# A change to a kernel

A Trainium2 kernel in Tile for eight cores. Each change is traced through the code before it is run; then its result is given, and at the end why.

## The inputs

From the reference program:

~~~python
D_MODEL = 1024
BATCH = 1
SEQ = 256
DEPTH = 2
N_RET_HEADS = 4
RET_QK_DIM = D_MODEL // N_RET_HEADS
RET_V_DIM = 2 * RET_QK_DIM
RET_QK_TOTAL = N_RET_HEADS * RET_QK_DIM
RET_V_TOTAL = N_RET_HEADS * RET_V_DIM
RET_IN_WIDTH = 2 * RET_QK_TOTAL + 2 * RET_V_TOTAL
RET_CHUNK = 128
ROPE_BASE = 10000.0
POOL_WINDOWS = (2, 4, 8, 16)
POOL_GROUPS = len(POOL_WINDOWS)
POOL_GROUP_WIDTH = D_MODEL // POOL_GROUPS
D_FF = ((8 * D_MODEL // 3 + 255) // 256) * 256
N_EXPERTS = 8
TOP_K = 2
D_FF_EXPERT = 7 * D_MODEL // 2
MOE_BLOCK = 256
N_MOD = 6
EPS = 1e-6
N_A = (DEPTH + 1) // 2
N_B = DEPTH // 2
kernel_name = 'hybrid_retention_pool_moe_adaln'
_drawn_inputs = setup_float32
def setup_float32(seed: int = 0) -> dict:
    key = jax.random.key(0)
    ks = jax.random.split(key, 24)
    f32 = jnp.float32
    nrm = lambda k, shape, s: jax.random.normal(k, shape, f32) * s
    D = D_MODEL
    return {
        'x': nrm(ks[0], (BATCH, SEQ, D), 1.0),
        'c': nrm(ks[1], (BATCH, D), 1.0),
        'ada_w': nrm(ks[2], (DEPTH, D, N_MOD * D), 0.5 * D ** -0.5),
        'ada_b': nrm(ks[3], (DEPTH, N_MOD * D), 0.01),
        'norm_gain': 1.0 + nrm(ks[4], (DEPTH, 2, D), 0.05),
        'ret_w_in': nrm(ks[5], (N_A, D, RET_IN_WIDTH), D ** -0.5),
        'ret_gn_gain': 1.0 + nrm(ks[6], (N_A, RET_V_TOTAL), 0.05),
        'ret_w_out': nrm(ks[7], (N_A, RET_V_TOTAL, D), RET_V_TOTAL ** -0.5),
        'ffn_w_gate': nrm(ks[8], (N_A, D, D_FF), D ** -0.5),
        'ffn_w_up': nrm(ks[9], (N_A, D, D_FF), D ** -0.5),
        'ffn_w_down': nrm(ks[10], (N_A, D_FF, D), D_FF ** -0.5),
        'pool_w': nrm(ks[11], (N_B, POOL_GROUPS, POOL_GROUP_WIDTH, POOL_GROUP_WIDTH), POOL_GROUP_WIDTH ** -0.5),
        'pool_b': nrm(ks[12], (N_B, POOL_GROUPS, POOL_GROUP_WIDTH), 0.01),
        'pool_scale': 1.0 + nrm(ks[13], (N_B, D), 0.1),
        'moe_router': nrm(ks[14], (N_B, D, N_EXPERTS), D ** -0.5),
        'moe_w_gate': nrm(ks[15], (N_B, N_EXPERTS, D, D_FF_EXPERT), D ** -0.5),
        'moe_w_up': nrm(ks[16], (N_B, N_EXPERTS, D, D_FF_EXPERT), D ** -0.5),
        'moe_w_down': nrm(ks[17], (N_B, N_EXPERTS, D_FF_EXPERT, D), D_FF_EXPERT ** -0.5),
        'final_norm_gain': 1.0 + nrm(ks[18], (D,), 0.05),
    }
def setup_float32(seed=0):
    import zlib
    import numpy as np
    out = dict(_drawn_inputs(seed))
    spreads = {}
    factors = {'ada_b': 3.062, 'ret_gn_gain': 5.315, 'pool_b': 23.048, 'pool_scale': 2.676}
    for name, (base, spread) in spreads.items():
        noise = np.random.default_rng([zlib.crc32(name.encode()), seed]).standard_normal(out[name].shape)
        drawn = base * np.exp(spread * noise) if base else spread * noise
        out[name] = __import__('jax').numpy.asarray(drawn.astype(out[name].dtype))
    for name, factor in factors.items():
        out[name] = (out[name] * factor).astype(out[name].dtype)
    return out
def setup_inputs():
    return {k: jnp.asarray(v).astype(jnp.bfloat16) for k, v in setup_float32(0).items()}
~~~

## The kernel

This version passes the check below. Parts that the changes do not touch are left out, as marked.

~~~python
import numpy as np
import ml_dtypes
import concourse.bass as bass
from concourse import mybir
from concourse.replica_groups import get_cc_xor_peer_info
A8 = ("core_a", "core_b", "hbm")
BF = mybir.dt.bfloat16
F32 = mybir.dt.float32
ALU = mybir.AluOpType
ACT = mybir.ActivationFunctionType
AX = mybir.AxisListType
G8 = [list(range(8))]
EPS = 1e-6
def input_shard_spec():
    return {
        "ret_gn_gain": (None, A8),
        "ret_w_out": (None, A8, None),
        "ffn_w_gate": (None, None, A8),
        "ffn_w_up": (None, None, A8),
        "ffn_w_down": (None, A8, None),
        "pool_w": (None, ("core_a", "core_b"), None, "hbm"),
        "pool_b": (None, ("core_a", "core_b"), "hbm"),
# ... lines 23 to 28 left out
def _consts():
    bf = ml_dtypes.bfloat16
    half = 128
# ... lines 32 to 34 left out
    ident = np.eye(128)
    lstrict = np.triu(np.ones((128, 128)), 1)
    iota = np.tile(np.arange(240)[None, :], (128, 1))
    sel = np.full((128, 4), -1.0)
    for p in range(128):
        sel[p, 0] = 112 + 4 * (p % 16)
        sel[p, 1 + (p // 16) % 2] = 64 + 4 * (p % 16) + (p // 16) // 2
    qsum = np.zeros((128, 128))
# ... lines 43 to 53 left out
        lg = np.log1p(-(2.0 ** (-5.0 - h)))
# ... lines 55 to 66 left out
    f = lambda a: np.ascontiguousarray(a.astype(bf))
    return dict(a=f(shared_a), b=f(shared_b), c=f(shared_c), dec=f(dec), band=f(band),
                oh=np.ascontiguousarray(oh.astype(np.float32)))
def kernel(tc, ins, outs):
    E = mybir.EngineType
    with tc.manual_schedule(engines={E.PE, E.Activation, E.DVE, E.Pool, E.SP}):
        _kernel(tc, ins, outs)
def _kernel(tc, ins, outs):
    nc = tc.nc
    E = mybir.EngineType
    C = _consts()
    T = {k: nc.inline_tensor(v, name="cst_" + k) for k, v in C.items()}
    SYNC = mybir.DependencyInfo(mybir.DependencyClass.Sync, mybir.DependencyReason.DATA)
    with (tc.sbuf_pool(name="main", bufs=1) as P, tc.sbuf_pool(name="wts", bufs=18) as W,
          tc.psum_pool(name="ps", bufs=5) as PS):
        def blk():
            return W.tile([128, 4096], BF, tag="w8", name="w8")
        held, turn = [], [0]
        def bank(dtype=F32):
            if held:
                assert dtype == F32
                turn[0] += 1
                return held[turn[0] % len(held)]
            return PS.tile([128, 512 if dtype == F32 else 1024], dtype, tag="b", name="bk")
        def mm(out, l, r, start, stop):
            nc.tensor.matmul(out, lhsT=l, rhs=r, start=start, stop=stop)
        def tl(shape, dt, name, tag=None, bufs=None):
            if tag is None:
                return P.tile(shape, dt, name=name)
            return P.tile(shape, dt, tag=tag, bufs=bufs, name=name)
        def t1(shape, dt, name):
            return tl(shape, dt, name, "t1", 10)
        def t2(shape, dt, name):
            return tl(shape, dt, name, "t2", 4)
        def th(shape, dt, name):
            return tl(shape, dt, name, "thb", 6)
        V, A, G = nc.vector, nc.scalar, nc.gpsimd
        c8 = tl([8, 128], BF, "c8")
        A.dma_start(out=c8[:], in_=ins["c"].rearrange("o (a f) -> (o a) f", a=8))
        ident = tl([128, 128], BF, "ident")
        A.dma_start(out=ident[:], in_=T["a"][:, :])
        rows = tl([128, 128], BF, "rows")
        G.dma_start(out=rows[0:96], in_=ins["ada_b"].rearrange("l (m f) -> (l m) f", f=128))
        G.dma_start(out=rows[96:128], in_=ins["norm_gain"].rearrange("l j (s f) -> (l j s) f", f=128))
        stream = []
        lim = [4 * 256]
        def sload(out, in_):
            i = nc.sync.dma_start(out=out, in_=in_)
            kb = 2 * int(np.prod(out.shape)) // 1024
            stream.append((i, kb))
            tot = 0
            for n in range(len(stream) - 1, -1, -1):
                tot += stream[n][1]
                if tot > lim[0] and n < len(stream) - 1:
                    tc.add_manual_dep(i.ins, stream[n][0].ins.name, SYNC, reason="stream depth")
                    break
            return i
        def part_(t, o, n, **kw):
            v = t[:, o:o + n]
            return v.rearrange("p (a f) -> p a f", **kw) if kw else v
        def kload(dst, src, pieces):
            n = dst.shape[1]
            st = n // pieces
            for i in range(pieces):
                sload(dst[:, i * st:(i + 1) * st], src[:, i * st:(i + 1) * st])
        adv = [ins["ada_w"][l].rearrange("(kc p) f -> p kc f", p=128) for l in range(2)]
        BX = blk()
# ... lines 134 to 156 left out
        BB = blk()
        aB = part_(BB, 0, 4096, a=8)
        kload(aB, adv[0][:, :, bass.ds(pid * 512 + 2048, 512)], 4)
        BC, BD = blk(), blk()
# ... lines 161 to 188 left out
        lstrict, qsum, iota240, sel = cc_[:, 0:128], cc_[:, 128:256], cc_[:, 256:496], cc_[:, 496:500]
        iota = iota240[:, 0:128]
        zsel = tl([128, 240], BF, "zsel")
        x3w = tl([128, 2, 192], BF, "x3w")
        qsf = tl([128, 128], F32, "qsf")
        WG = ins["moe_w_gate"][0, 0].rearrange("(kc p) f -> p kc f", p=128)
        WU = ins["moe_w_up"][0, 0].rearrange("(kc p) f -> p kc f", p=128)
        WD = ins["moe_w_down"][0, 0].rearrange("(b p) f -> p b f", p=128)
        NG = 7
        moe_w = []
        def load_moe(g):
            if g < NG - 1:
                moe_w.append(tuple(part_(blk(), 0, 4096, a=a) for a in (8, 8, 4)))
            tg, tu, td = moe_w[g]
            if g < 3:
                kload(tg, WG[:, :, g * 512:g * 512 + 512], 8)
                kload(tu, WU[:, :, g * 512:g * 512 + 512], 8)
                for b in range(4):
                    for h in range(2):
                        sload(td[:, b, h * 512:h * 512 + 512], WD[:, g * 4 + b, h * 512:h * 512 + 512])
            else:
                kload(tg, WG[:, :, g * 512:g * 512 + 512], 4)
                kload(tu, WU[:, :, g * 512:g * 512 + 512], 4)
                if g < NG - 1:
                    kload(td, WD[:, g * 4:g * 4 + 4, :], 4)
                else:
                    for b in (0, 2):
                        sload(td[:, b:b + 2, 0:512], WD[:, g * 4 + b:g * 4 + b + 2, 0:512])
                    for q in (2, 3):
                        sload(td[:, :, q * 256:q * 256 + 256], WD[:, g * 4:g * 4 + 4, q * 256:q * 256 + 256])
# ... lines 219 to 221 left out
        G.dma_start(out=rows2[0:2], in_=ins["ret_gn_gain"].rearrange("o (b f) -> (o b) f", b=2))
        G.dma_start(out=rows2[2:3], in_=ins["pool_b"].rearrange("o g f -> (o g) f"))
        G.dma_start(out=rows2[3:4], in_=ins["pool_scale"][:, :])
        zz = tl([128, 512], BF, "zz")
        V.memset(zz[:], 0.0)
        ones = tl([128, 128], BF, "ones")
# ... lines 228 to 234 left out
        by = [PS.tile([128, 512], F32, tag=f"by{i}", bufs=1, name=f"by{i}") for i in range(3)]
        wm = by[2]
        def warm(n):
            for _ in range(n):
                mm(wm[:], zz[:, 0:128], zz[:], True, True)
        def table(f):
            A.activation(dmy[:], epst[:], f)
        def exchange(items, sems=1):
            outs_ = [it[0] for it in items]
            with tc.collective(replica_groups=G8, shared_outs=outs_, sems=sems) as cc:
                tot = [0] * sems
                dst = [[] for _ in range(sems)]
                for it in items:
                    d, s_, kind, pat = it[:4]
                    k = it[4] if len(it) > 4 else 0
                    tot[k] += cc.remote_dma_broadcast_einops(d, s_, remote_sem=cc.sems[k], **{kind: pat})
                    dst[k].append(d)
                for k in range(sems):
                    cc.wait_inc(cc.sems[k], tot[k], acquire=dst[k])
# ... lines 254 to 261 left out
        V.tensor_copy(out=ccol[:], in_=tp[:, 0:8])
# ... lines 263 to 265 left out
        V.tensor_copy(out=cols[:, 0:128], in_=tp2[:, 0:128])
# ... lines 267 to 270 left out
        def mod_mm(ws, name):
            pm = bank()
            i = 0
            for w in ws:
                for b in range(w.shape[2] // 128):
                    for kc in range(8):
                        mm(pm[:, i:i + 1], w[:, kc, b * 128:b * 128 + 128], ccol[:, kc:kc + 1], kc == 0, kc == 7)
                    i += 1
            t = tl([128, i], F32, name)
            V.tensor_copy(out=t[:], in_=pm[:, 0:i])
            r = tl([128, 8, i], F32, name + "r")
            return t, r
        def mod_finish(r, c0, n):
            V.tensor_add(out=modf[:, c0:c0 + 8 * n], in0=r[:].rearrange("p r j -> p (r j)"), in1=cols[:, c0:c0 + 8 * n])
            m0, m1 = c0 // 8, c0 // 8 + n
            V.tensor_copy(out=own[:, m0:m1], in_=mods[:, m0:m1, bass.ds(pidv, 1)].rearrange("p m o -> p (m o)"))
        def acol(l, m, gi, name):
            a = tl([128, 8], F32, name)
            V.scalar_tensor_tensor(out=a[:], in0=mods[:, l * 6 + m], scalar=1.0,
                                   in1=cols[:, 96 + gi * 8:104 + gi * 8], op0=ALU.add, op1=ALU.mult)
            return a
        def pick(a, name):
            o = tl([128, 1], F32, name)
            V.tensor_copy(out=o[:], in_=a[:, bass.ds(pidv, 1)])
            return o
        pidg = nc.gpsimd.partition_id()
        G.tensor_copy(out=xin[:], in_=xf[:, :, bass.ds(pidg * 128, 128)])
# ... lines 298 to 301 left out
        V.scalar_tensor_tensor(out=sqx[:, 0, 512:1024], in0=xf[:, 0, 512:1024], scalar=1.0, in1=xf[:, 0, 512:1024], op0=ALU.mult, op1=ALU.mult,
                               accum_out=ssh[:, 0:1])
        A.activation(sqx[:, 1, 0:512], xf[:, 1, 0:512], ACT.Square, accum_out=ssq[:, 1:2])
        V.scalar_tensor_tensor(out=sqx[:, 1, 512:1024], in0=xf[:, 1, 512:1024], scalar=1.0, in1=xf[:, 1, 512:1024], op0=ALU.mult, op1=ALU.mult,
                               accum_out=ssh[:, 1:2])
        V.tensor_add(out=ssq[:], in0=ssq[:], in1=ssh[:])
# ... lines 308 to 322 left out
        for kc in range(8):
# ... lines 324 to 352 left out
        def vg(c, o):
            for kc in range(8):
                mm(bv[c][:, o:o + 256], hn[:, kc, c * 128:c * 128 + 128], wvg[:, kc, o:o + 256], kc == 0, kc == 7)
            if o:
                A.activation(sg[:, c], bv[c][:, 256:512], ACT.Silu)
            else:
                V.tensor_copy(out=vs[:, c], in_=bv[c][:, 0:256])
# ... lines 360 to 367 left out
        V.tensor_mul(out=pt[:, 0:256], in0=bs[:, 0:256], in1=dec[:, 0:256])
        V.tensor_mul(out=pt[:, 256:384], in0=bs[:, 256:384], in1=dec[:, 256:384])
# ... lines 370 to 387 left out
        V.tensor_copy(out=cols[:, 128:132], in_=tpx[:, 0:4])
# ... lines 389 to 392 left out
        V.tensor_copy(out=x0[:], in_=tp3[:, 0:256])
        warm(9)
        gsu = tl([128, 4], F32, "gsu")
        V.tensor_add(out=gsu[:], in0=gsr[:, bass.ds(slot0, 1), :].rearrange("p o f -> p (o f)"),
                     in1=gsr[:, bass.ds(slot0 + 1, 1), :].rearrange("p o f -> p (o f)"))
        gm2 = tl([128, 2], F32, "gm2")
        V.scalar_tensor_tensor(out=gm2[:], in0=gsu[:, 0:2], scalar=1.0 / 512 / 512, in1=gsu[:, 0:2], op0=ALU.mult, op1=ALU.mult)
        gva = tl([128, 2], F32, "gva")
        V.scalar_tensor_tensor(out=gva[:], in0=gsu[:, 2:4], scalar=1.0 / 512, in1=gm2[:], op0=ALU.mult, op1=ALU.subtract)
        V.tensor_scalar(out=gva[:], in0=gva[:], scalar1=0.0, scalar2=None, op0=ALU.max)
# ... lines 403 to 405 left out
        V.scalar_tensor_tensor(out=gnb[:], in0=gsu[:, 0:2], scalar=-1.0 / 512, in1=grs[:], op0=ALU.mult, op1=ALU.mult)
        on = t1([128, 2, 256], BF, "on")
# ... lines 408 to 410 left out
        V.tensor_scalar(out=on[:, 0], in0=bo[0][:, 0:256], scalar1=grs[:, 0:1], scalar2=gnb[:, 0:1], op0=ALU.mult, op1=ALU.add)
# ... lines 412 to 416 left out
        V.tensor_scalar(out=y[:, 0], in0=by_[0][:, 0:256], scalar1=cols[:, 128:129], scalar2=None, op0=ALU.mult)
# ... lines 418 to 422 left out
        V.tensor_scalar(out=x0a[:], in0=x0[:], scalar1=a2o[:], scalar2=None, op0=ALU.mult)
        ga2 = tl([128, 1], F32, "ga2")
        V.tensor_mul(out=ga2[:], in0=own[:, 2:3], in1=a2o[:])
        ub1 = tl([128, 258], BF, "ub1")
        V.tensor_copy(out=ub1[:, 256:258], in_=own[:, 3:4].broadcast_to([128, 2]))
        def proj_rs(chunks, tag, extra=[], sems=1, mid=None):
            part = tl([128, 8, 256], BF, "pa" + tag, "part", 1)
            rec = tl([128, 8, 256], BF, "re" + tag, "rec", 1)
            n = len(chunks)
            def seg(bb, b, i0, i1):
                for i in range(i0, i1):
                    mm(bb[:, 0:256], chunks[i][0][:, b * 128:b * 128 + 128], chunks[i][1], i == 0, i == n - 1)
# ... lines 435 to 452 left out
        FB = ((0, 128), (128, 128), (256, 96))
        mm1 = {}
        def mid_o():
            mm1["t"] = mod_mm([aC, aD], "mC")
            warm(3)
        bb = proj_rs([(wo[:, 0], y[:, 0]), (wo[:, 1], y[:, 1])], "o", mid=mid_o)
        mC, mCr = mm1["t"]
        def residual_send(bb, g, ga, xo, xa, ub, w, tag, extra=[], pair=False):
            xn = tl([128, 256], F32, "x" + tag, "x", 3)
            warm(5)
# ... lines 463 to 487 left out
        def rstd_cols(sr, tag):
            sm = tl([128, 2], F32, "sm" + tag)
            V.tensor_reduce(out=sm[:], in_=sr[:].rearrange("p r f -> p f r"), axis=AX.X, op=ALU.add)
            rs = tl([128, 2], F32, "rs" + tag)
            A.activation(rs[:], sm[:], ACT.Abs_reciprocal_sqrt, bias=epst[:], scale=1.0 / 1024)
            return rs
        def row_bc(cols_, n, out, eng):
            bb = bank()
            for i in range(n):
                dg = th([128, 128], BF, "dg")
                V.tensor_scalar(out=dg[:], in0=ident[:], scalar1=cols_[:, i:i + 1], scalar2=None, op0=ALU.mult)
                mm(bb[:, i * 128:i * 128 + 128], ones[:], dg[:], True, True)
            eng(out=out, in_=bb[:, 0:n * 128])
# ... lines 501 to 568 left out
        bb = proj_rs([(fd[:, 0], act[:, 0]), (fd[:, 1], act[:, 1]), (fd[0:96, 2], act[0:96, 2])], "f", mid=mid_f)
# ... lines 570 to 572 left out
        V.tensor_scalar(out=x2b[:], in0=x2[:], scalar1=st3["gb"][:], scalar2=None, op0=ALU.add)
# ... lines 574 to 584 left out
        V.tensor_scalar(out=zt[:, 0:128], in0=bz[0][:, 0:128], scalar1=rs3[:, 0:1], scalar2=None, op0=ALU.mult)
# ... lines 586 to 605 left out
        V.tensor_copy(out=stt[:, 0:16], in_=bl[:, 0:16])
        V.tensor_copy(out=utx[:, 2:4], in_=x3t)
        str_ = tl([128, 8, 26], F32, "str_")
        h4 = tl([128, 8, 2, 128], BF, "h4", "hn", 1)
# ... lines 610 to 617 left out
        g2bc = tl([128, 1024], F32, "g2bc", "ur", 1)
# ... lines 619 to 622 left out
        V.tensor_reduce(out=sm[:], in_=str_[:].rearrange("p r f -> p f r"), axis=AX.X, op=ALU.add)
# ... lines 624 to 626 left out
        lg = tl([128, 2, 8], F32, "lg")
        mx = tl([128, 2, 8], F32, "mx")
        for c in range(2):
            V.scalar_tensor_tensor(out=lg[:, c], in0=sm[:, c * 8:c * 8 + 8], scalar=rs4[:, c:c + 1], in1=sm[:, 18:26],
                                   op0=ALU.mult, op1=ALU.add)
        for c in range(2):
            V.max(out=mx[:, c], in_=lg[:, c])
        le = lg[:, :, bass.ds(pidv, 1)].rearrange("p c o -> p (c o)")
        maskb = tl([128, 2], BF, "maskb")
        V.tensor_tensor(out=maskb[:], in0=le, in1=mx[:, :, 1], op=ALU.is_ge)
        bp_ = bank()
        mm(bp_[:, 0:1], lstrict, maskb[:, 0:1], True, True)
        mm(bp_[:, 1:2], lstrict, maskb[:, 1:2], True, False)
        mm(bp_[:, 1:2], ones[:], maskb[:, 0:1], False, True)
        posm = tl([128, 2], F32, "posm")
        big = tl([128, 2], F32, "big")
        V.tensor_scalar(out=big[:], in0=maskb[:], scalar1=-1000.0, scalar2=1000.0, op0=ALU.mult, op1=ALU.add)
        V.tensor_add(out=posm[:], in0=bp_[:, 0:2], in1=big[:])
        Gr = th([128, 2, 128], BF, "Gr")
        for c in range(2):
            V.tensor_scalar(out=Gr[:, c], in0=iota, scalar1=posm[:, c:c + 1], scalar2=rs4[:, c:c + 1],
                            op0=ALU.is_equal, op1=ALU.mult)
        warm(1)
        bh = [bank() for _ in range(4)]
        he = tl([128, 8, 128], BF, "he", "he", 1)
        for r in range(8):
            src = bh[r // 2][:, (r % 2) * 128:(r % 2) * 128 + 128]
            for c in range(2):
                mm(src, h4[:, r, c, :], Gr[:, c], c == 0, c == 1)
        for r in (0, 2, 1, 3, 4, 6, 5, 7):
            src = bh[r // 2][:, (r % 2) * 128:(r % 2) * 128 + 128]
            if (r // 2) % 2 == 0:
                V.tensor_scalar(out=he[:, r], in0=src, scalar1=mods[:, 9, r:r + 1], scalar2=None, op0=ALU.add)
            else:
                A.activation(he[:, r], src, ACT.Identity, bias=mods[:, 9, r:r + 1])
        mall = tl([128, 2, 8], BF, "mall")
        for c in range(2):
            V.tensor_scalar(out=mall[:, c], in0=lg[:, c], scalar1=mx[:, c, 1:2], scalar2=None, op0=ALU.is_ge)
        def choose_arm():
            bcn = bank()
            for c in range(2):
                mm(bcn[0:1, 0:8], ones[:, 0:1], mall[:, c], c == 0, c == 1)
            most = tl([1, 5], F32, "most")
            V.tensor_reduce(out=most[:, 0:1], in_=bcn[0:1, 0:8], axis=AX.X, op=ALU.max)
            V.tensor_scalar(out=most[:, 1:2], in0=most[:, 0:1], scalar1=10.5, scalar2=None, op0=ALU.is_ge)
            for i, lim_ in enumerate((128.5, 160.5)):
                V.scalar_tensor_tensor(out=most[:, 2 + i:3 + i], in0=most[:, 0:1], scalar=lim_, in1=most[:, 1 + i:2 + i], op0=ALU.is_ge, op1=ALU.add)
            cnt = tl([1, 1], mybir.dt.int32, "cnt")
            V.scalar_tensor_tensor(out=cnt[:], in0=most[:, 0:1], scalar=192.5, in1=most[:, 3:4], op0=ALU.is_ge, op1=ALU.add)
            return cnt
        df = tl([128, 2], F32, "df")
        V.tensor_sub(out=df[:], in0=mx[:, :, 0], in1=mx[:, :, 1])
        tnh = tl([128, 2], F32, "tnh")
        A.activation(tnh[:], df[:], ACT.Tanh, scale=0.5)
        ist = tl([128, 2], F32, "ist")
        V.tensor_tensor(out=ist[:], in0=le, in1=mx[:, :, 0], op=ALU.is_ge)
        V.tensor_scalar(out=ist[:], in0=ist[:], scalar1=1.0, scalar2=-0.5, op0=ALU.mult, op1=ALU.add)
        gt = tl([128, 2], F32, "gt")
        V.tensor_mul(out=gt[:], in0=ist[:], in1=tnh[:])
        V.tensor_scalar(out=gt[:], in0=gt[:], scalar1=0.5, scalar2=None, op0=ALU.add)
        Gg = th([128, 2, 128], BF, "Gg")
        for c in range(2):
            V.tensor_scalar(out=Gg[:, c], in0=iota, scalar1=posm[:, c:c + 1], scalar2=gt[:, c:c + 1],
                            op0=ALU.is_equal, op1=ALU.mult)
        SEG = ((0, 512), (512, 256), (768, 256))
        acs = {}
        GT = tl([128, 2, 128], BF, "GT")
        fgb = t1([128, 256], BF, "fgb")
        def down(g, C=128, bs=range(4)):
            ac, td = acs[g], moe_w[g][2]
            for b in bs:
                st_, sp_ = (g == 0 and b == 0), (g == NG - 1 and b == 3)
                for bb, (o, n) in zip(by, SEG):
                    mm(bb[0:C, 0:n], ac[:, b * C:b * C + C], td[:, b, o:o + n], st_, sp_)
        def gate_up(g, C=128, mid=None):
            tg, tu, td = moe_w[g]
            bgt, but = bank(), bank()
            sl = t2([128, 512], F32, "sl")
            ac = tl([128, 512], BF, "ac", *(("ac", 3) if g != 1 else ("acl", 1)))
            late = g >= 3
            for bb, w in ((bgt, tg), (but, tu)):
                if late:
                    for kc in range(8):
                        for b in range(4):
                            mm(bb[:, b * C:b * C + C], w[:, kc, b * 128:b * 128 + 128], he[:, kc, 0:C], kc == 0 and b == 0, kc == 7 and b == 3)
                        if kc == 3 and w is tg and g < NG - 1:
                            down(g - 1, C if g > 2 else 128)
                        if kc == 1 and w is tg and g == NG - 1:
                            down(g - 1, C, (0, 1))
                    if g == NG - 1 and w is tu:
                        down(g - 1, C, (2, 3))
                else:
                    for b in range(4):
                        for kc in range(8):
                            mm(bb[:, b * C:b * C + C], w[:, kc, b * 128:b * 128 + 128], he[:, kc, 0:C], kc == 0, kc == 7)
                    if mid and w is tg:
                        mid()
                    if g > 0 and w is tg:
                        down(g - 1, C if g > 2 else 128)
                if w is tg:
                    A.activation(sl[:, 0:4 * C], bgt[:, 0:4 * C], ACT.Silu)
            for hf in range(2):
                hs = slice(hf * 2 * C, hf * 2 * C + 2 * C)
                V.tensor_mul(out=ac[:, hs], in0=sl[:, hs], in1=but[:, hs])
            acs[g] = ac
        arm_in = {}
        def count_arms():
            arm_in["cnt"] = choose_arm()
        def load_arm():
            cnt = arm_in["cnt"]
            cntv = nc.values_load(cnt[0:1, 0:1], engines=[E.PE, E.Activation, E.DVE, E.Pool, E.SP], min_val=0, max_val=4)
            arm_in["ovd"] = {e: cntv for e in (E.PE, E.Activation, E.DVE, E.Pool, E.SP)}
            tc.switch_hint(arm_in["ovd"], 5, "ovf")
        for g in range(2):
            gate_up(g, mid=(count_arms, load_arm)[g])
            if g == 1:
                btg = bank(BF)
                for c in range(2):
                    nc.tensor.transpose(btg[:, c * 128:c * 128 + 128], Gg[:, c], ident[:])
                V.tensor_copy(out=GT[:].rearrange("p c f -> p (c f)"), in_=btg[:, 0:256])
            if g == 1:
                V.tensor_copy(out=qsf[:], in_=qsum)
                self_ = tl([128, 4], F32, "self")
                V.tensor_copy(out=self_[:], in_=sel)
                V.tensor_scalar(out=zsel[:], in0=iota240, scalar1=self_[:, 0:1], scalar2=None, op0=ALU.is_equal)
                for h in range(2):
                    V.tensor_scalar(out=x3w[:, h], in0=iota240[:, 0:192], scalar1=self_[:, 1 + h:2 + h], scalar2=None, op0=ALU.is_equal)
                G.dma_start(out=fgb[:], in_=ins["final_norm_gain"].rearrange("(o q f) -> o q f", o=1, q=4).broadcast_to([32, 4, 256]))
        part = tl([128, 2, 1024], BF, "partm", "part", 1)
        rec = tl([128, 2, 1024], BF, "recm", "rec", 1)
        def groups(C):
            for g in range(2, NG):
                gate_up(g, C)
                if g == 3:
                    load_moe(NG - 1)
            ac, td = acs[NG - 1], moe_w[NG - 1][2]
            ys = t2([128, 1024], BF, "ys")
            def last_down(i):
                o, n = SEG[i]
                for b in range(4):
                    mm(by[i][0:C, 0:n], ac[:, b * C:b * C + C], td[:, b, o:o + n], False, b == 3)
                for q in range(o, o + n, 256):
                    V.tensor_mul(out=ys[:, q:q + 256], in0=by[i][:, q - o:q - o + 256], in1=g2bc[:, q:q + 256])
            def last_scatter(q):
                for c in range(2):
                    bb = bank()
                    mm(bb[:, 0:256], GT[:, c], ys[:, q * 256:q * 256 + 256], True, True)
                    if c == 0 or q == 1:
                        A.copy(out=part[:, c, q * 256:q * 256 + 256], in_=bb[:, 0:256])
                    else:
                        V.tensor_copy(out=part[:, c, q * 256:q * 256 + 256], in_=bb[:, 0:256])
            last_down(0)
            last_down(1)
            last_scatter(0)
            last_scatter(1)
            last_down(2)
            last_scatter(2)
            last_scatter(3)
        def groups_over(X):
            K = 128 + X
            hx = rec[:].rearrange("p c f -> p (c f)")[:, 0:8 * K].rearrange("p (r k) -> p r k", r=8)
            pos2 = tl([128, 2], F32, "pos2", "pos2", 1)
            V.tensor_scalar(out=pos2[:], in0=posm[:], scalar1=-float(128), scalar2=None, op0=ALU.add)
            G2 = th([128, 2, 128], BF, "G2")
            G2g = th([128, 2, 128], BF, "G2g")
            GT2 = th([128, 2, 128], BF, "GT2")
            for c in range(2):
                V.tensor_scalar(out=G2[:, c, 0:X], in0=iota[:, 0:X], scalar1=pos2[:, c:c + 1], scalar2=rs4[:, c:c + 1],
                                op0=ALU.is_equal, op1=ALU.mult)
            per = 512 // X
            for r in range(8):
                if r % per == 0:
                    bb = bank()
                o = bb[:, (r % per) * X:(r % per) * X + X]
                for c in range(2):
                    mm(o, h4[:, r, c, :], G2[:, c, 0:X], c == 0, c == 1)
                if r % 2:
                    V.tensor_scalar(out=hx[:, r, 128:K], in0=o, scalar1=mods[:, 9, r:r + 1], scalar2=None, op0=ALU.add)
                else:
                    A.activation(hx[:, r, 128:K], o, ACT.Identity, bias=mods[:, 9, r:r + 1])
            A.copy(out=hx[:, :, 0:128], in_=he[:])
            hold = held.pop() if X == 128 else None
            half = 256 // X
            lastf = (half - 1, 2 * half - 1, 7)
            def yt_(f):
                if f // half < 2:
                    return by[1 + f // half][:, 256 + (f % half) * X:256 + (f % half) * X + X]
                f -= 2 * half
                return hold[:, f * X:f * X + X]
            def down_over(g, acx):
                td = moe_w[g][2]
                for f in range(8):
                    for b in range(4):
                        mm(yt_(f), td[:, b, f * 128:f * 128 + 128], acx(b), X == 128 and g == 0 and f == 4 and b == 0, g == NG - 1 and b == 3 and f in lastf)
            for g in range(2):
                bgt, but = bank(), bank()
                for bb, w in ((bgt, moe_w[g][0]), (but, moe_w[g][1])):
                    for b in range(4):
                        for kc in range(8):
                            mm(bb[:, b * X:b * X + X], w[:, kc, b * 128:b * 128 + 128], hx[:, kc, 128:K], kc == 0, kc == 7)
                sl = t2([128, 512], F32, "slx")
                A.activation(sl[:, 0:4 * X], bgt[:, 0:4 * X], ACT.Silu)
                V.tensor_mul(out=part[:, g, 0:4 * X], in0=sl[:, 0:4 * X], in1=but[:, 0:4 * X])
            for c in range(2):
                V.tensor_scalar(out=G2g[:, c, 0:X], in0=iota[:, 0:X], scalar1=pos2[:, c:c + 1], scalar2=gt[:, c:c + 1],
                                op0=ALU.is_equal, op1=ALU.mult)
            bb = bank()
            for c in range(2):
                mm(bb[0:X, c * 128:c * 128 + 128], G2g[:, c, 0:X], ident[:], True, True)
            V.tensor_copy(out=GT2[0:X].rearrange("p c f -> p (c f)"), in_=bb[0:X, 0:256])
            for g in range(2):
                down_over(g, lambda b: part[:, g, b * X:b * X + X])
            nb = 512 // K
            def downs(g):
                if g == 1:
                    down(1)
                    return
                ac = part[:, g % 2, 0:4 * K].rearrange("p (b k) -> p b k", b=4)
                for b in range(4):
                    for bb, (o, n) in zip(by, SEG):
                        mm(bb[:, 0:n], ac[:, b, 0:128], moe_w[g][2][:, b, o:o + n], False, g == NG - 1 and b == 3 and o == 0)
                down_over(g, lambda b: ac[:, b, 128:K])
            for g in range(2, NG):
                if nb == 3:
                    b0, b1, b2 = bank(), bank(), bank()
                    place = ([b0[:, i * K:i * K + K] for i in range(3)] + [b1[:, 0:K]],
                             [b2[:, i * K:i * K + K] for i in range(3)] + [b1[:, K:2 * K]])
                    pieces = [(b0[:, 0:3 * K], b2[:, 0:3 * K], 0, 3 * K), (b1[:, 0:K], b1[:, K:2 * K], 3 * K, K)]
                else:
                    bs_ = [bank() for _ in range(4)]
                    place = [[bs_[2 * z + i // 2][:, (i % 2) * K:(i % 2) * K + K] for i in range(4)] for z in range(2)]
                    pieces = [(bs_[i][:, 0:2 * K], bs_[2 + i][:, 0:2 * K], i * 2 * K, 2 * K) for i in range(2)]
                for z in range(2):
                    for b in range(4):
                        for kc in range(8):
                            mm(place[z][b], moe_w[g][z][:, kc, b * 128:b * 128 + 128], hx[:, kc, :], kc == 0, kc == 7)
                    if z == 0:
                        downs(g - 1)
                for pg, pu, o, n in pieces:
                    sl = t2([128, 512], F32, "slx")
                    A.activation(sl[:, 0:n], pg, ACT.Silu)
                    V.tensor_mul(out=part[:, g % 2, o:o + n], in0=sl[:, 0:n], in1=pu)
                if g == 3:
                    load_moe(NG - 1)
# ... lines 871 to 892 left out
        def combine():
            exchange(srec, sems=2)
            table(ACT.Abs_reciprocal_sqrt)
            bx = bank()
            for c in range(2):
                for hf in range(2):
                    o = 64 - c * 64
                    mm(bx[:, hf * 128:hf * 128 + 128], x3w[:, hf, o:o + 128], xr[:, c, :], c == 0 and hf == 0, False)
            for q in range(4):
                for c in range(2):
                    o = 112 - (c * 64 + q)
                    mm(bx[:, 0:256], zsel[:, o:o + 128], rec[:, c, q * 256:q * 256 + 256], False, c == 1 and q == 3)
            fsq = t1([128, 256], F32, "fsq")
            fss = tl([128, 1], F32, "fss", "fss", 1)
            A.activation(fsq[:], bx[:, 0:256], ACT.Square, accum_out=fss[:])
            bf2 = bank()
            mm(bf2[:, 0:1], qsf[:], fss[:], True, True)
            frs = tl([128, 1], F32, "frs", "frs", 1)
            A.activation(frs[:], bf2[:, 0:1], ACT.Abs_reciprocal_sqrt, bias=epst[:], scale=1.0 / 1024)
            fo = pw[:].rearrange("p c f -> p (c f)")
            V.scalar_tensor_tensor(out=fo, in0=bx[:, 0:256], scalar=frs[:], in1=fgb[:], op0=ALU.mult, op1=ALU.mult)
            exchange([(fr[c * 64:c * 64 + 64], fo[c * 64:c * 64 + 64], "repeat", "R p f -> S p R f", c) for c in range(2)], sems=2)
        moe_w.append(moe_w[2])
        sent = list(stream)
        for arm in tc.Switch(arm_in["ovd"], 5, "ovf"):
            stream[:] = sent
            held.clear()
            if arm < 2:
                groups(112 if arm == 0 else 128)
            else:
                held.extend([bank() for _ in range(5)])
                groups_over((32, 64, 128)[arm - 2])
            combine()
        ov = outs[0][0].rearrange("(c r a) (q f) -> c (a q) r f", c=2, r=8, q=4)
# ... lines 927 to 929 left out
~~~

## The check

Each version is built for the chip and then run in the instruction-level simulator with its race detector on. The run must end, and the outputs must be finite and agree with the reference within bounds. A version can fail by a data race, a semaphore race, a deadlock, NaN or inf, wrong values, a read of memory that it has not written, or a refusal by the build. The simulator fills memory that was never written with NaN and refuses most reads of bytes that still belong to an earlier tile. Tile gives a tile its slot at its first write; tiles of one tag take their slots in the order in which the code first writes them, while other ready work may be reordered; a deadlock over slots is found when the kernel is built. The race detector takes semaphore waits and drains, with what follows from them, as order. Queue order serves between TensorE's matmuls and transposes, except in the row-tile case below; on another engine it does not order a compute instruction's write after an earlier compute instruction's read, whatever the distance. It also counts as data races, when nothing orders them, two engines on one PSUM bank and 32-partition quadrant, reads included; two matmuls from different row tiles of one tiling mode into one bank and quadrant; and two Pool instructions in which different Q7 cores both read or both write the same 16 partitions, the cores being counted from each operand's start partition. A wait on an engine's compute instruction covers its earlier compute instructions. Most reads of SBUF or PSUM bytes last written under another tensor's name are refused, padding included.

## Change 1, to the kernel above

~~~diff
--- before.py
+++ after.py
@@ -86,7 +86,7 @@
             if held:
                 assert dtype == F32
                 turn[0] += 1
-                return held[turn[0] % len(held)]
+                return held[(turn[0] - 1) % len(held)]
             return PS.tile([128, 512 if dtype == F32 else 1024], dtype, tag="b", name="bk")
         def mm(out, l, r, start, stop):
             nc.tensor.matmul(out, lhsT=l, rhs=r, start=start, stop=stop)
@@ -646,34 +646,41 @@
         for c in range(2):
             V.tensor_scalar(out=Gr[:, c], in0=iota, scalar1=posm[:, c:c + 1], scalar2=rs4[:, c:c + 1],
                             op0=ALU.is_equal, op1=ALU.mult)
+        mall = tl([128, 2, 8], BF, "mall")
+        for c in range(2):
+            V.tensor_scalar(out=mall[:, c], in0=lg[:, c], scalar1=mx[:, c, 1:2], scalar2=None, op0=ALU.is_ge)
         warm(1)
+        bcn = bank()
         bh = [bank() for _ in range(4)]
         he = tl([128, 8, 128], BF, "he", "he", 1)
         for r in range(8):
             src = bh[r // 2][:, (r % 2) * 128:(r % 2) * 128 + 128]
             for c in range(2):
                 mm(src, h4[:, r, c, :], Gr[:, c], c == 0, c == 1)
+        for c in range(2):
+            mm(bcn[0:1, 0:8], ones[:, 0:1], mall[:, c], c == 0, c == 1)
         for r in (0, 2, 1, 3, 4, 6, 5, 7):
             src = bh[r // 2][:, (r % 2) * 128:(r % 2) * 128 + 128]
             if (r // 2) % 2 == 0:
                 V.tensor_scalar(out=he[:, r], in0=src, scalar1=mods[:, 9, r:r + 1], scalar2=None, op0=ALU.add)
             else:
                 A.activation(he[:, r], src, ACT.Identity, bias=mods[:, 9, r:r + 1])
-        mall = tl([128, 2, 8], BF, "mall")
-        for c in range(2):
-            V.tensor_scalar(out=mall[:, c], in0=lg[:, c], scalar1=mx[:, c, 1:2], scalar2=None, op0=ALU.is_ge)
         def choose_arm():
-            bcn = bank()
-            for c in range(2):
-                mm(bcn[0:1, 0:8], ones[:, 0:1], mall[:, c], c == 0, c == 1)
             most = tl([1, 5], F32, "most")
             V.tensor_reduce(out=most[:, 0:1], in_=bcn[0:1, 0:8], axis=AX.X, op=ALU.max)
-            V.tensor_scalar(out=most[:, 1:2], in0=most[:, 0:1], scalar1=10.5, scalar2=None, op0=ALU.is_ge)
+            V.tensor_scalar(out=most[:, 1:2], in0=most[:, 0:1], scalar1=112.5, scalar2=None, op0=ALU.is_ge)
             for i, lim_ in enumerate((128.5, 160.5)):
                 V.scalar_tensor_tensor(out=most[:, 2 + i:3 + i], in0=most[:, 0:1], scalar=lim_, in1=most[:, 1 + i:2 + i], op0=ALU.is_ge, op1=ALU.add)
             cnt = tl([1, 1], mybir.dt.int32, "cnt")
             V.scalar_tensor_tensor(out=cnt[:], in0=most[:, 0:1], scalar=192.5, in1=most[:, 3:4], op0=ALU.is_ge, op1=ALU.add)
             return cnt
+        cnt = choose_arm()
+        bg0 = bank()
+        for b in range(4):
+            for kc in range(8):
+                mm(bg0[:, b * 128:b * 128 + 128], moe_w[0][0][:, kc, b * 128:b * 128 + 128], he[:, kc], kc == 0, kc == 7)
+        cntv = nc.values_load(cnt[0:1, 0:1], engines=[E.PE, E.Activation, E.DVE, E.Pool, E.SP], min_val=0, max_val=4)
+        ovd = {e: cntv for e in (E.PE, E.Activation, E.DVE, E.Pool, E.SP)}
         df = tl([128, 2], F32, "df")
         V.tensor_sub(out=df[:], in0=mx[:, :, 0], in1=mx[:, :, 1])
         tnh = tl([128, 2], F32, "tnh")
@@ -698,11 +705,11 @@
                 st_, sp_ = (g == 0 and b == 0), (g == NG - 1 and b == 3)
                 for bb, (o, n) in zip(by, SEG):
                     mm(bb[0:C, 0:n], ac[:, b * C:b * C + C], td[:, b, o:o + n], st_, sp_)
-        def gate_up(g, C=128, mid=None):
+        def gate_up(g, C):
             tg, tu, td = moe_w[g]
-            bgt, but = bank(), bank()
+            bgt, but = bg0 if g == 0 else bank(), bank()
             sl = t2([128, 512], F32, "sl")
-            ac = tl([128, 512], BF, "ac", *(("ac", 3) if g != 1 else ("acl", 1)))
+            ac = tl([128, 512], BF, "ac", "ac", 3)
             late = g >= 3
             for bb, w in ((bgt, tg), (but, tu)):
                 if late:
@@ -710,53 +717,45 @@
                         for b in range(4):
                             mm(bb[:, b * C:b * C + C], w[:, kc, b * 128:b * 128 + 128], he[:, kc, 0:C], kc == 0 and b == 0, kc == 7 and b == 3)
                         if kc == 3 and w is tg and g < NG - 1:
-                            down(g - 1, C if g > 2 else 128)
+                            down(g - 1, C)
                         if kc == 1 and w is tg and g == NG - 1:
                             down(g - 1, C, (0, 1))
                     if g == NG - 1 and w is tu:
                         down(g - 1, C, (2, 3))
-                else:
+                elif g > 0 or w is tu:
                     for b in range(4):
                         for kc in range(8):
                             mm(bb[:, b * C:b * C + C], w[:, kc, b * 128:b * 128 + 128], he[:, kc, 0:C], kc == 0, kc == 7)
-                    if mid and w is tg:
-                        mid()
                     if g > 0 and w is tg:
-                        down(g - 1, C if g > 2 else 128)
+                        down(g - 1, C)
                 if w is tg:
-                    A.activation(sl[:, 0:4 * C], bgt[:, 0:4 * C], ACT.Silu)
+                    if g == 0:
+                        A.activation(sl[:, 0:4 * C].rearrange("p (b k) -> p b k", b=4), bgt[:].rearrange("p (b k) -> p b k", b=4)[:, :, 0:C], ACT.Silu)
+                    else:
+                        A.activation(sl[:, 0:4 * C], bgt[:, 0:4 * C], ACT.Silu)
             for hf in range(2):
                 hs = slice(hf * 2 * C, hf * 2 * C + 2 * C)
                 V.tensor_mul(out=ac[:, hs], in0=sl[:, hs], in1=but[:, hs])
             acs[g] = ac
-        arm_in = {}
-        def count_arms():
-            arm_in["cnt"] = choose_arm()
-        def load_arm():
-            cnt = arm_in["cnt"]
-            cntv = nc.values_load(cnt[0:1, 0:1], engines=[E.PE, E.Activation, E.DVE, E.Pool, E.SP], min_val=0, max_val=4)
-            arm_in["ovd"] = {e: cntv for e in (E.PE, E.Activation, E.DVE, E.Pool, E.SP)}
-            tc.switch_hint(arm_in["ovd"], 5, "ovf")
-        for g in range(2):
-            gate_up(g, mid=(count_arms, load_arm)[g])
-            if g == 1:
-                btg = bank(BF)
-                for c in range(2):
-                    nc.tensor.transpose(btg[:, c * 128:c * 128 + 128], Gg[:, c], ident[:])
-                V.tensor_copy(out=GT[:].rearrange("p c f -> p (c f)"), in_=btg[:, 0:256])
-            if g == 1:
-                V.tensor_copy(out=qsf[:], in_=qsum)
-                self_ = tl([128, 4], F32, "self")
-                V.tensor_copy(out=self_[:], in_=sel)
-                V.tensor_scalar(out=zsel[:], in0=iota240, scalar1=self_[:, 0:1], scalar2=None, op0=ALU.is_equal)
-                for h in range(2):
-                    V.tensor_scalar(out=x3w[:, h], in0=iota240[:, 0:192], scalar1=self_[:, 1 + h:2 + h], scalar2=None, op0=ALU.is_equal)
-                G.dma_start(out=fgb[:], in_=ins["final_norm_gain"].rearrange("(o q f) -> o q f", o=1, q=4).broadcast_to([32, 4, 256]))
+        qsf_in = tl([128, 4], F32, "self")
+        def prep():
+            bb = bank()
+            for c in range(2):
+                mm(bb[:, c * 128:c * 128 + 128], Gg[:, c], ident[:], True, True)
+            V.tensor_copy(out=GT[:].rearrange("p c f -> p (c f)"), in_=bb[:, 0:256])
+            V.tensor_copy(out=qsf[:], in_=qsum)
+            V.tensor_copy(out=qsf_in[:], in_=sel)
+            V.tensor_scalar(out=zsel[:], in0=iota240, scalar1=qsf_in[:, 0:1], scalar2=None, op0=ALU.is_equal)
+            for h in range(2):
+                V.tensor_scalar(out=x3w[:, h], in0=iota240[:, 0:192], scalar1=qsf_in[:, 1 + h:2 + h], scalar2=None, op0=ALU.is_equal)
+        G.dma_start(out=fgb[:], in_=ins["final_norm_gain"].rearrange("(o q f) -> o q f", o=1, q=4).broadcast_to([32, 4, 256]))
         part = tl([128, 2, 1024], BF, "partm", "part", 1)
         rec = tl([128, 2, 1024], BF, "recm", "rec", 1)
         def groups(C):
-            for g in range(2, NG):
+            for g in range(NG):
                 gate_up(g, C)
+                if g == 1:
+                    prep()
                 if g == 3:
                     load_moe(NG - 1)
             ac, td = acs[NG - 1], moe_w[NG - 1][2]
@@ -766,11 +765,11 @@
                 for b in range(4):
                     mm(by[i][0:C, 0:n], ac[:, b * C:b * C + C], td[:, b, o:o + n], False, b == 3)
                 for q in range(o, o + n, 256):
-                    V.tensor_mul(out=ys[:, q:q + 256], in0=by[i][:, q - o:q - o + 256], in1=g2bc[:, q:q + 256])
+                    V.tensor_mul(out=ys[0:C, q:q + 256], in0=by[i][0:C, q - o:q - o + 256], in1=g2bc[0:C, q:q + 256])
             def last_scatter(q):
                 for c in range(2):
                     bb = bank()
-                    mm(bb[:, 0:256], GT[:, c], ys[:, q * 256:q * 256 + 256], True, True)
+                    mm(bb[:, 0:256], GT[0:C, c], ys[0:C, q * 256:q * 256 + 256], True, True)
                     if c == 0 or q == 1:
                         A.copy(out=part[:, c, q * 256:q * 256 + 256], in_=bb[:, 0:256])
                     else:
@@ -785,28 +784,30 @@
         def groups_over(X):
             K = 128 + X
             hx = rec[:].rearrange("p c f -> p (c f)")[:, 0:8 * K].rearrange("p (r k) -> p r k", r=8)
+            G2g = th([128, 2, 128], BF, "G2g")
+            GT2 = th([128, 2, 128], BF, "GT2")
+            hold = held.pop(0) if X == 128 else None
             pos2 = tl([128, 2], F32, "pos2", "pos2", 1)
             V.tensor_scalar(out=pos2[:], in0=posm[:], scalar1=-float(128), scalar2=None, op0=ALU.add)
             G2 = th([128, 2, 128], BF, "G2")
-            G2g = th([128, 2, 128], BF, "G2g")
-            GT2 = th([128, 2, 128], BF, "GT2")
             for c in range(2):
                 V.tensor_scalar(out=G2[:, c, 0:X], in0=iota[:, 0:X], scalar1=pos2[:, c:c + 1], scalar2=rs4[:, c:c + 1],
                                 op0=ALU.is_equal, op1=ALU.mult)
-            per = 512 // X
+            bum, bgx, bux = bank(), bank(), bank()
+            for b in range(4):
+                for kc in range(8):
+                    mm(bum[:, b * 128:b * 128 + 128], moe_w[0][1][:, kc, b * 128:b * 128 + 128], he[:, kc], kc == 0, kc == 7)
             for r in range(8):
-                if r % per == 0:
-                    bb = bank()
-                o = bb[:, (r % per) * X:(r % per) * X + X]
                 for c in range(2):
-                    mm(o, h4[:, r, c, :], G2[:, c, 0:X], c == 0, c == 1)
-                if r % 2:
+                    mm((bgx, bux)[r // 4][:, (r % 4) * X:(r % 4) * X + X], h4[:, r, c, :], G2[:, c, 0:X], c == 0, c == 1)
+            for r in range(8):
+                o = (bgx, bux)[r // 4][:, (r % 4) * X:(r % 4) * X + X]
+                if r < 4:
                     V.tensor_scalar(out=hx[:, r, 128:K], in0=o, scalar1=mods[:, 9, r:r + 1], scalar2=None, op0=ALU.add)
                 else:
                     A.activation(hx[:, r, 128:K], o, ACT.Identity, bias=mods[:, 9, r:r + 1])
             A.copy(out=hx[:, :, 0:128], in_=he[:])
-            hold = held.pop() if X == 128 else None
-            half = 256 // X
+            half = min(4, 256 // X)
             lastf = (half - 1, 2 * half - 1, 7)
             def yt_(f):
                 if f // half < 2:
@@ -818,15 +819,17 @@
                 for f in range(8):
                     for b in range(4):
                         mm(yt_(f), td[:, b, f * 128:f * 128 + 128], acx(b), X == 128 and g == 0 and f == 4 and b == 0, g == NG - 1 and b == 3 and f in lastf)
-            for g in range(2):
-                bgt, but = bank(), bank()
-                for bb, w in ((bgt, moe_w[g][0]), (but, moe_w[g][1])):
-                    for b in range(4):
-                        for kc in range(8):
-                            mm(bb[:, b * X:b * X + X], w[:, kc, b * 128:b * 128 + 128], hx[:, kc, 128:K], kc == 0, kc == 7)
+            for bb, w in ((bgx, moe_w[0][0]), (bux, moe_w[0][1])):
+                for b in range(4):
+                    for kc in range(8):
+                        mm(bb[:, b * X:b * X + X], w[:, kc, b * 128:b * 128 + 128], hx[:, kc, 128:K], kc == 0, kc == 7)
+            p0 = part[:, 0, 0:4 * K].rearrange("p (b k) -> p b k", b=4)
+            for pg, pu, o, n in ((bg0, bum, 0, 128), (bgx, bux, 128, X)):
                 sl = t2([128, 512], F32, "slx")
-                A.activation(sl[:, 0:4 * X], bgt[:, 0:4 * X], ACT.Silu)
-                V.tensor_mul(out=part[:, g, 0:4 * X], in0=sl[:, 0:4 * X], in1=but[:, 0:4 * X])
+                A.activation(sl[:, 0:4 * n], pg[:, 0:4 * n], ACT.Silu)
+                V.tensor_mul(out=p0[:, :, o:o + n], in0=sl[:, 0:4 * n].rearrange("p (b k) -> p b k", b=4),
+                             in1=pu[:, 0:4 * n].rearrange("p (b k) -> p b k", b=4))
+            prep()
             for c in range(2):
                 V.tensor_scalar(out=G2g[:, c, 0:X], in0=iota[:, 0:X], scalar1=pos2[:, c:c + 1], scalar2=gt[:, c:c + 1],
                                 op0=ALU.is_equal, op1=ALU.mult)
@@ -834,19 +837,14 @@
             for c in range(2):
                 mm(bb[0:X, c * 128:c * 128 + 128], G2g[:, c, 0:X], ident[:], True, True)
             V.tensor_copy(out=GT2[0:X].rearrange("p c f -> p (c f)"), in_=bb[0:X, 0:256])
-            for g in range(2):
-                down_over(g, lambda b: part[:, g, b * X:b * X + X])
             nb = 512 // K
             def downs(g):
-                if g == 1:
-                    down(1)
-                    return
                 ac = part[:, g % 2, 0:4 * K].rearrange("p (b k) -> p b k", b=4)
                 for b in range(4):
                     for bb, (o, n) in zip(by, SEG):
-                        mm(bb[:, 0:n], ac[:, b, 0:128], moe_w[g][2][:, b, o:o + n], False, g == NG - 1 and b == 3 and o == 0)
+                        mm(bb[:, 0:n], ac[:, b, 0:128], moe_w[g][2][:, b, o:o + n], g == 0 and b == 0, g == NG - 1 and b == 3 and o == 0)
                 down_over(g, lambda b: ac[:, b, 128:K])
-            for g in range(2, NG):
+            for g in range(1, NG):
                 if nb == 3:
                     b0, b1, b2 = bank(), bank(), bank()
                     place = ([b0[:, i * K:i * K + K] for i in range(3)] + [b1[:, 0:K]],
@@ -914,13 +912,14 @@
             exchange([(fr[c * 64:c * 64 + 64], fo[c * 64:c * 64 + 64], "repeat", "R p f -> S p R f", c) for c in range(2)], sems=2)
         moe_w.append(moe_w[2])
         sent = list(stream)
-        for arm in tc.Switch(arm_in["ovd"], 5, "ovf"):
+        for arm in tc.Switch(ovd, 5):
             stream[:] = sent
             held.clear()
+            held.extend([bank() for _ in range(4)] + [bg0])
+            turn[0] = 0
             if arm < 2:
                 groups(112 if arm == 0 else 128)
             else:
-                held.extend([bank() for _ in range(5)])
                 groups_over((32, 64, 128)[arm - 2])
             combine()
         ov = outs[0][0].rearrange("(c r a) (q f) -> c (a q) r f", c=2, r=8, q=4)
~~~

### Trace

1. Hunks in order.
 - `bank()` now returns `held[(turn[0] - 1) % len(held)]`.
 - `mall` moves ahead of the `he` gather. `bcn` becomes a bank taken before `bh`, and its matmuls follow the `bh` matmuls.
 - The arm threshold goes from 10.5 to 112.5. `choose_arm()` and `values_load` now run straight after `he`, with group 0's gate product in a new bank `bg0` between them.
 - `gate_up` loses `mid`, uses `bg0` for g = 0, and puts every `ac` in tag "ac" (3). "acl" and `switch_hint` go.
 - `prep()` builds `GT`, `qsf`, `zsel` and `x3w` inside the arms, by plain matmul. The `fgb` DMA moves out.
 - `groups` runs all seven groups at width C. `ys` and `GT` are cut to `0:C`.
 - `groups_over` takes `hold` from the front, pre-assigns `bum`, `bgx` and `bux`, caps `half` at 4, and treats groups 0 and 1 at full width K.
 - Every arm now holds four banks plus `bg0`.

2. PSUM slots before the Switch. "b" has 5 slots and `by0` to `by2` take the other three banks. First writes run `bp_`, `bh[0..3]`, `bcn`, `bg0`. `bp_` is last read by the `posm` add, ahead of `Gr`, which every `bh` matmul needs, so five slots can come free for `bh` and `bcn`. `bg0` is a sixth tile. Its first matmul needs `he[:, 0]`, and the later ones need all of `he`, which means all `bh` reads. Those reads run on V and A and need nothing from `bg0`. `bcn` is read once, by `tensor_reduce`, which needs only `mall`. No cycle forms here.

3. Slots inside the arms. `held.extend([bank() for _ in range(4)] + [bg0])` makes four new tiles beside the live `bg0`: 4 + 1 = 5. `bh` and `bcn` are dead by then. The suspicion: `bg0` outlives arm 0, since arm 1 reads it too, while each arm makes four tiles. With slots taken from a free pool, each arm needs only four slots beside `bg0`'s. The same holds for `Gg` in "thb" (6 slots): `Gg`, `G2`, `G2g` and `GT2` are four tiles in an arm. How Switch carries slot state between arms is not printed, so this remains a residual risk.

4. Rotation in `groups`, with held = h0, h1, h2, h3, bg0 and turn 0.
 - The expression `bg0 if g == 0 else bank(), bank()` parses as a pair. So g0 gives bg0, h0; g1 gives h1, h2; `prep` gives h3; g2 gives bg0, h0; g3 gives h1, h2; g6 gives h2, h3.
 - The scatters take bg0, h0, h1 and so on.
 - When g2 overwrites bg0, its reader, group 0's Silu, is earlier in the code and on the same tile, so the write-after-read edge is tracked. No pair shares a bank.
 - After 14 + 8 turns, `bx` is h2 and `bf2` is h3: distinct, as needed, because `bx` is read again after `bf2`.

5. Is g = 0 consistent at C = 112? `bg0` has stride 128 per block. The activation reads `[:, :, 0:C]` of a `(b k)` view, [128,4,112], and writes `sl[:, 0:448]` compactly. `but` is written at stride 112 over 448 columns. `elif g > 0 or w is tu` skips only the product already made. `ac` is compact at 112, and `down` slices `b * C`. It closes.

6. Does `by` start correctly? `down(0)` now runs in `gate_up(1)` with `st_` true for b = 0, on all three banks. On trn2 that clears the bits of the whole bank on the quadrants written, as the Trainium skill's PSUM page states; 112 rows cover all four quadrants. Groups 1 to 6 then accumulate on the same 112 rows. Rows 112 to 127 keep old data, but `ys[0:C]` reads `by[i][0:C]` and `g2bc[0:C]`, and the scatter contracts `GT[0:C, c]` with `ys[0:C]`. Nothing unwritten is read. The two operands start at partition 0 and have equal extents.

7. Arm choice. `most` is the largest count over experts. 112 or fewer gives 0, up to 128 gives 1, up to 160 gives 2, up to 192 gives 3, above gives 4. Positions start at 0, so 112 tokens use 0 to 111. Does every core pick alike? The count is a maximum over all eight columns of `mall`, made from `lg`, so it does not depend on the core's own column. `cnt` is written before `values_load` reads it, and the wait follows from the tile dependency.

8. `prep()`. `mm(bb, Gg[:, c], ident, True, True)` is Gg transposed, in F32, so the F32 assertion of `bank` holds. The second start clears bits, not data, and nothing accumulates. `GT`, `qsf`, `zsel`, `x3w` and `self` are written in every arm: in `groups` after g = 1, before `last_scatter`; in `groups_over` after the first products. `combine` reads `qsf`, `zsel` and `x3w` later. `fgb` is filled before the Switch under its own name.

9. `groups_over`, X = 128. `held.pop(0)` removes h0, leaving h1, h2, h3, bg0. Then bum = h1, bgx = h2, bux = h3, `prep` takes bg0 and the `GT2` bank is h1. Is `bg0` still needed when `prep` overwrites it? The `p0` loop reads it first, and `bum` as well. g = 1 takes h2, h3, bg0, h1: four distinct. For X = 32 and 64: bum = h0, bgx = h1, bux = h2, prep h3, `GT2` bg0. Then three (K = 160) or four (K = 192) distinct banks of five follow.

10. `bgx` and `bux` hold the gathers, four blocks of X each, at most 512 columns. V reads `bgx` and A reads `bux`, so the two readers use different banks. The gate and up products overwrite them after needing all of `hx`, hence after those reads. `p0[:, :, 0:128]` comes from `bg0` and `bum`, and the X part from `bgx` and `bux`. V has one PSUM input in each multiply.

11. Accumulation for the overflow columns. `downs(0)`, at g = 1, starts each `by` bank with b = 0, clearing the bits at columns 256 and up. `down_over(0)` then overwrites there. With `half` = 4 for X = 32, f = 0..3 sit in `by[1]` from column 256 and f = 4..7 in `by[2]`; `lastf` = (3, 7, 7) matches. X = 64 ends at column 512. X = 128 places f = 4..7 in `hold`, started at f = 4, b = 0. `part[:, g % 2]` alternates: g = 1 reads half 0 and writes half 1; g = 2 reads half 1 and writes half 0; g = 6 reads half 1 and writes half 0. The tail of `groups_over` is left out.

12. Removed pieces. "acl" frees space. With three "ac" slots, group g's tile is last read while group g + 1 runs, so two live tiles suffice. `load_moe(NG - 1)` at g = 3 still follows the last use of group 2's weights in code order. `tc.Switch(ovd, 5)` drops a name that belonged to the removed hint.

13. Weighing. No certain fault appears. The riskiest new access is `bg0`, written before the Switch and reused as a held bank in every arm; it is closed by `held.extend([bank() for _ in range(4)] + [bg0])`, which keeps the total at five. What remains is a possible build-time slot deadlock across arms, or something in the left-out tail. The forecast is a pass.

Verdict before the run: it passes the check (chance of passing: 77 in 100).

### Result

The version passed the check.

## Why change 1 passed

A near version read memory that it had not written, or went out of bounds:

~~~text
concourse.bass_interp.WorkerFailure: Worker process crashed during simulation: 1 (exit code 1), 2 (exit code 1), 3 (exit code 1), 4 (exit code 1), 5 (exit code 1), 6 (exit code 1), 7 (exit code 1), 8 (exit code 1)
Worker 1 raised RuntimeError: Attempt to read data for psum tensor by0_246 (id: 1) accessed memory that's partially uninitialized
(The other workers' errors are in this exception's `raised`, and on stderr.)
~~~

From that version to this one:

~~~diff
--- before.py
+++ after.py
@@ -766,9 +766,9 @@
                     mm(by[i][0:C, 0:n], ac[:, b * C:b * C + C], td[:, b, o:o + n], False, b == 3)
                 for q in range(o, o + n, 256):
-                    V.tensor_mul(out=ys[:, q:q + 256], in0=by[i][:, q - o:q - o + 256], in1=g2bc[:, q:q + 256])
+                    V.tensor_mul(out=ys[0:C, q:q + 256], in0=by[i][0:C, q - o:q - o + 256], in1=g2bc[0:C, q:q + 256])
             def last_scatter(q):
                 for c in range(2):
                     bb = bank()
-                    mm(bb[:, 0:256], GT[:, c], ys[:, q * 256:q * 256 + 256], True, True)
+                    mm(bb[:, 0:256], GT[0:C, c], ys[0:C, q * 256:q * 256 + 256], True, True)
                     if c == 0 or q == 1:
                         A.copy(out=part[:, c, q * 256:q * 256 + 256], in_=bb[:, 0:256])
~~~

The place most easily broken is the end of `groups` in the arm with C = 112. Groups 0 and 1 used to run before the Switch at 128 columns, and `down(g - 1, C if g > 2 else 128)` put all 128 rows of `by` in place. After the change `for g in range(NG)` runs all seven groups at C, so `mm(bb[0:C, 0:n], ...)` writes rows 0 to 111 only, and no printed line that this arm runs writes rows 112 to 127 of `by[0]`.

The near version still read `by[i][:, q - o:q - o + 256]`, all 128 rows. Its message names `by0_246` as "partially uninitialized", which fits that multiply in `last_down(0)`, the only printed read of `by[0]`. `by[2]` differs: `warm` writes its 128 rows through `wm`. `by[i][0:C, ...]` and `g2bc[0:C, ...]` keep the read within the written rows.

`ys` then has only C valid rows, so the scatter takes `GT[0:C, c]` with `ys[0:C, ...]`. Dropping 16 rows loses nothing: arm 0 is chosen when no expert has more than 112 tokens, so positions end at 111.

The rule that a read needs written bytes comes from the message. On the chip, unwritten PSUM reads as 0.0 in the first kernel of a fresh process and afterwards holds what earlier kernels left, by the Trainium skill's PSUM page; the near version was not run there.

The trace in hindsight. The forecast was right. Step 6 decided it, by matching the rows written at 112 to `by[i][0:C]`, `g2bc[0:C]` and the scatter's `GT[0:C, c]`. One statement in it does not hold for `by[0]` in the simulator: "Rows 112 to 127 keep old data". For `by[0]` the message shows bytes never written; only `by[2]` is known from printed lines to be filled, by `warm`. Recounted, the bank rotations of steps 4 and 9, the thresholds of step 7 and the `half` values of step 11 hold. Step 13 ranked `bg0` as riskiest, while the near run failed at `by0`. The doubt in steps 3 and 13 over slots across arms is settled for the build. Step 12 guessed about the dropped Switch name, and step 11 left the tail of `groups_over` unseen. Step 10's reason is too broad: the first gate matmul into `bgx` reads only `hx[:, 0, 128:K]`, so its order after the other gather reads of that bank comes from the dependencies that Tile tracks on the tile, not from a need for all of `hx`.

To carry over. When work that filled all partitions of an accumulator is narrowed to C rows, check that every later read of it, and of what is computed from it, is cut to the same rows unless the other rows are written too.
